# Sample-side top-256 key selection split over two partition halves with list exchange and threshold mask; prompt bias mask signalled per row block

A Trainium2 kernel in raw Bass, reviewed for correctness before it was run.

## The reference

~~~python
import math
import functools
import jax
import jax.numpy as jnp
from jax import lax
import numpy as np
D_MODEL = 1024
BATCH = 1
SEQ = 512
DEPTH = 1
DEC_BATCH = 8
DEC_SEQ = 8
PAST_LEN = 2048
PAGE_SIZE = 128
N_HEADS = 8
HEAD_DIM = 128
HD_ATT = N_HEADS * HEAD_DIM
ATT_SCALE = HEAD_DIM ** -0.5
N_IDX_HEADS = 8
IDX_DIM = 64
IDX_SCALE = IDX_DIM ** -0.5 * N_IDX_HEADS ** -0.5
TOPK_MAX = 256
Q_BLOCK = 32
N_BUCKETS = 32
MAX_DISTANCE = 128
CHUNK = 128
SG_GROUPS = 8
SG_GROUP_DIM = 128
D_SG = SG_GROUPS * SG_GROUP_DIM
D_FF = 2816
CONV_W = 3
EPS = 1e-6
IN_SPLIT_SIZES = (HD_ATT, HD_ATT, HD_ATT, N_IDX_HEADS * IDX_DIM, N_IDX_HEADS, IDX_DIM, D_SG, D_SG, D_MODEL, D_MODEL)
W_IN_COLS = sum(IN_SPLIT_SIZES)
kernel_name = 'hybrid_dsa_gmlp_convffn_step'
def rmsnorm(x, g):
    xf = x.astype(jnp.float32)
    y = xf * lax.rsqrt(jnp.mean(xf * xf, axis=-1, keepdims=True) + EPS)
    return (y * g.astype(jnp.float32)).astype(x.dtype)
def rel_bucket(dist):
    n = jnp.maximum(dist, 0)
    max_exact = N_BUCKETS // 2
    nf = jnp.maximum(n, max_exact).astype(jnp.float32)
    large = max_exact + (jnp.log(nf / max_exact) / math.log(MAX_DISTANCE / max_exact)
                         * (N_BUCKETS - max_exact)).astype(jnp.int32)
    return jnp.where(n < max_exact, n, jnp.minimum(large, N_BUCKETS - 1))
def project(xn, w_in):
    B, T, _ = xn.shape
    h = xn @ w_in
    offs = np.cumsum(IN_SPLIT_SIZES)[:-1].tolist()
    q, k, v, iq, iw, ik, su, sv, ga, gb = jnp.split(h, offs, axis=-1)
    return (q.reshape(B, T, N_HEADS, HEAD_DIM), k.reshape(B, T, N_HEADS, HEAD_DIM),
            v.reshape(B, T, N_HEADS, HEAD_DIM), iq.reshape(B, T, N_IDX_HEADS, IDX_DIM),
            iw, ik, su, sv, ga, gb)
def dsa_select(iq, iw, ik, q_pos, topk):
    rel = jax.nn.relu(jnp.einsum('bthd,bsd->bths', iq, ik).astype(jnp.float32))
    score = jnp.einsum('bths,bth->bts', rel, iw.astype(jnp.float32)) * IDX_SCALE
    key_pos = jnp.arange(ik.shape[1], dtype=jnp.int32)
    score = jnp.where(key_pos[None, None, :] <= q_pos[None, :, None], score, -jnp.inf)
    _, idx = lax.top_k(score, topk)
    valid = idx <= q_pos[None, :, None]
    return idx, valid
def dsa_attend(q, k_sel, v_sel, idx, valid, q_pos, rel_bias):
    B, T = q.shape[:2]
    logits = jnp.einsum('bthd,btkhd->bthk', q, k_sel).astype(jnp.float32) * ATT_SCALE
    bias = rel_bias[rel_bucket(q_pos[None, :, None] - idx)]
    logits = logits + jnp.swapaxes(bias, -1, -2).astype(jnp.float32)
    logits = jnp.where(valid[:, :, None, :], logits, -jnp.inf)
    p = jax.nn.softmax(logits, axis=-1).astype(v_sel.dtype)
    out = jnp.einsum('bthk,btkhd->bthd', p, v_sel)
    return out.reshape(B, T, HD_ATT)
def dsa_prompt(q, k, v, iq, iw, ik, rel_bias):
    B, S = q.shape[:2]
    topk = min(TOPK_MAX, S // 4)
    gather = jax.vmap(lambda rows, ids: rows[ids])
    def block(i):
        s0 = i * Q_BLOCK
        qb = lax.dynamic_slice_in_dim(q, s0, Q_BLOCK, axis=1)
        iqb = lax.dynamic_slice_in_dim(iq, s0, Q_BLOCK, axis=1)
        iwb = lax.dynamic_slice_in_dim(iw, s0, Q_BLOCK, axis=1)
        q_pos = s0 + jnp.arange(Q_BLOCK, dtype=jnp.int32)
        idx, valid = dsa_select(iqb, iwb, ik, q_pos, topk)
        return dsa_attend(qb, gather(k, idx), gather(v, idx), idx, valid, q_pos, rel_bias)
    out = lax.map(block, jnp.arange(S // Q_BLOCK, dtype=jnp.int32))
    return jnp.swapaxes(out, 0, 1).reshape(B, S, HD_ATT)
def dsa_sample(q, k, v, iq, iw, ik, cache_k, cache_v, cache_idx_k, page_table, rel_bias):
    DB, DS = q.shape[:2]
    past = page_table.shape[1] * PAGE_SIZE
    topk = min(TOPK_MAX, (past + DS) // 4)
    ik_past = cache_idx_k[page_table].reshape(DB, past, IDX_DIM)
    ik_all = jnp.concatenate([ik_past.astype(ik.dtype), ik], axis=1)
    q_pos = past + jnp.arange(DS, dtype=jnp.int32)
    idx, valid = dsa_select(iq, iw, ik_all, q_pos, topk)
    is_past = (idx < past)[..., None, None]
    pidx = jnp.minimum(idx, past - 1)
    phys = jax.vmap(lambda pt, ids: pt[ids])(page_table, pidx // PAGE_SIZE)
    slot = pidx % PAGE_SIZE
    nidx = jnp.clip(idx - past, 0, DS - 1)
    gather = jax.vmap(lambda rows, ids: rows[ids])
    k_sel = jnp.where(is_past, cache_k[phys, slot].astype(k.dtype), gather(k, nidx))
    v_sel = jnp.where(is_past, cache_v[phys, slot].astype(v.dtype), gather(v, nidx))
    return dsa_attend(q, k_sel, v_sel, idx, valid, q_pos, rel_bias)
def spatial_gating(su, sv, g, w_s, b):
    B, T, _ = su.shape
    u = jax.nn.gelu(su)
    v = rmsnorm(jax.nn.gelu(sv), g)
    n_chunks = -(-T // CHUNK)
    pad = n_chunks * CHUNK - T
    vc = jnp.pad(v, ((0, 0), (0, pad), (0, 0))).reshape(B, n_chunks, CHUNK, SG_GROUPS, SG_GROUP_DIM)
    causal = jnp.tril(jnp.ones((CHUNK, CHUNK), dtype=bool))
    w_causal = jnp.where(causal[None], w_s, 0).astype(vc.dtype)
    s = jnp.einsum('gts,bcsgd->bctgd', w_causal, vc) + b.T[:, :, None]
    s = s.reshape(B, n_chunks * CHUNK, D_SG)[:, :T]
    return u * s, v
def conv_ffn(xn, conv_state, w_up, conv_w, conv_b, w_down):
    T = xn.shape[1]
    h = xn @ w_up
    hp = jnp.concatenate([conv_state.astype(h.dtype), h], axis=1)
    c = conv_b
    for j in range(CONV_W):
        c = c + conv_w[j] * hp[:, j:j + T]
    gate, val = jnp.split(c, 2, axis=-1)
    return (jax.nn.silu(gate) * val) @ w_down, hp[:, T:]
def trunk_layer(x, conv_state, attend, norm_mix_g, w_in, sg_norm_g, sg_w_s, sg_b, w_branch_a, w_branch_b,
                w_out, norm_ffn_g, w_up, ffn_conv_w, ffn_conv_b, w_down):
    xn = rmsnorm(x, norm_mix_g)
    q, k, v, iq, iw, ik, su, sv, ga, gb = project(xn, w_in)
    o_a = attend(q, k, v, iq, iw, ik)
    o_b, sg_v = spatial_gating(su, sv, sg_norm_g, sg_w_s, sg_b)
    merged = jax.nn.sigmoid(ga) * (o_a @ w_branch_a) + jax.nn.sigmoid(gb) * (o_b @ w_branch_b)
    x = x + merged @ w_out
    h, new_conv = conv_ffn(rmsnorm(x, norm_ffn_g), conv_state, w_up, ffn_conv_w, ffn_conv_b, w_down)
    return x + h, (k, v, ik, new_conv, sg_v)
def setup_inputs(seed: int = 0) -> dict:
    key = jax.random.key(seed)
    ks = jax.random.split(key, 24)
    f32 = jnp.float32
    n_pages = PAST_LEN // PAGE_SIZE
    n_used = DEC_BATCH * n_pages
    n_phys = n_used + n_used // 4
    def nrm(k, shape, scale=1.0):
        return jax.random.normal(k, shape, f32) * scale
    page_table = jax.random.permutation(ks[6], n_phys)[:n_used].reshape(DEC_BATCH, n_pages).astype(jnp.int32)
    return {
        'x_prompt': nrm(ks[0], (BATCH, SEQ, D_MODEL)),
        'x_sample': nrm(ks[1], (DEC_BATCH, DEC_SEQ, D_MODEL)),
        'cache_k': nrm(ks[2], (DEPTH, n_phys, PAGE_SIZE, N_HEADS, HEAD_DIM)),
        'cache_v': nrm(ks[3], (DEPTH, n_phys, PAGE_SIZE, N_HEADS, HEAD_DIM)),
        'cache_idx_k': nrm(ks[4], (DEPTH, n_phys, PAGE_SIZE, IDX_DIM)),
        'state_ffn_conv': nrm(ks[5], (DEPTH, DEC_BATCH, CONV_W - 1, 2 * D_FF)),
        'page_table': page_table,
        'rel_bias': nrm(ks[7], (N_BUCKETS, N_HEADS), 0.5),
        'norm_mix_g': 1.0 + nrm(ks[8], (DEPTH, D_MODEL), 0.05),
        'w_in': nrm(ks[9], (DEPTH, D_MODEL, W_IN_COLS), D_MODEL ** -0.5),
        'sg_norm_g': 1.0 + nrm(ks[10], (DEPTH, D_SG), 0.05),
        'sg_w_s': nrm(ks[11], (DEPTH, SG_GROUPS, CHUNK, CHUNK), CHUNK ** -0.5),
        'sg_b': 1.0 + nrm(ks[12], (DEPTH, SG_GROUPS, CHUNK), 0.05),
        'w_branch_a': nrm(ks[13], (DEPTH, HD_ATT, D_MODEL), HD_ATT ** -0.5),
        'w_branch_b': nrm(ks[14], (DEPTH, D_SG, D_MODEL), D_SG ** -0.5),
        'w_out': nrm(ks[15], (DEPTH, D_MODEL, D_MODEL), D_MODEL ** -0.5),
        'norm_ffn_g': 1.0 + nrm(ks[16], (DEPTH, D_MODEL), 0.05),
        'w_up': nrm(ks[17], (DEPTH, D_MODEL, 2 * D_FF), D_MODEL ** -0.5),
        'ffn_conv_w': nrm(ks[18], (DEPTH, CONV_W, 2 * D_FF), CONV_W ** -0.5),
        'ffn_conv_b': nrm(ks[19], (DEPTH, 2 * D_FF), 0.01),
        'w_down': nrm(ks[20], (DEPTH, D_FF, D_MODEL), D_FF ** -0.5),
        'norm_final_g': 1.0 + nrm(ks[21], (D_MODEL,), 0.05),
    }
def reference(x_prompt, x_sample, cache_k, cache_v, cache_idx_k, state_ffn_conv, page_table, rel_bias,
              norm_mix_g, w_in, sg_norm_g, sg_w_s, sg_b, w_branch_a, w_branch_b, w_out, norm_ffn_g,
              w_up, ffn_conv_w, ffn_conv_b, w_down, norm_final_g):
    yp, ys = x_prompt, x_sample
    kp_l, vp_l, ikp_l, cp_l = [], [], [], []
    ks_l, vs_l, iks_l, cs_l, sgs_l = [], [], [], [], []
    for l in range(DEPTH):
        lw = (norm_mix_g[l], w_in[l], sg_norm_g[l], sg_w_s[l], sg_b[l], w_branch_a[l], w_branch_b[l],
              w_out[l], norm_ffn_g[l], w_up[l], ffn_conv_w[l], ffn_conv_b[l], w_down[l])
        attend_p = functools.partial(dsa_prompt, rel_bias=rel_bias)
        attend_s = functools.partial(dsa_sample, cache_k=cache_k[l], cache_v=cache_v[l],
                                     cache_idx_k=cache_idx_k[l], page_table=page_table, rel_bias=rel_bias)
        conv0 = jnp.zeros((yp.shape[0], CONV_W - 1, 2 * D_FF), yp.dtype)
        yp, (kp, vp, ikp, cp, _) = trunk_layer(yp, conv0, attend_p, *lw)
        ys, (k_s, v_s, ik_s, c_s, sg_s) = trunk_layer(ys, state_ffn_conv[l], attend_s, *lw)
        kp_l.append(kp); vp_l.append(vp); ikp_l.append(ikp); cp_l.append(cp)
        ks_l.append(k_s); vs_l.append(v_s); iks_l.append(ik_s); cs_l.append(c_s); sgs_l.append(sg_s)
    y_prompt = rmsnorm(yp, norm_final_g)
    y_sample = rmsnorm(ys, norm_final_g)
    return (y_prompt, y_sample,
            jnp.stack(kp_l), jnp.stack(vp_l), jnp.stack(ikp_l), jnp.stack(cp_l),
            jnp.stack(ks_l), jnp.stack(vs_l), jnp.stack(iks_l), jnp.stack(cs_l), jnp.stack(sgs_l))
_drawn_inputs = setup_inputs
def setup_inputs(seed=0):
    import zlib
    import numpy as np
    out = dict(_drawn_inputs(seed))
    spreads = {}
    factors = {'sg_b': 3.138, 'ffn_conv_b': 8.0}
    for name, (base, spread) in spreads.items():
        noise = np.random.default_rng([zlib.crc32(name.encode()), seed]).standard_normal(out[name].shape)
        drawn = base * np.exp(spread * noise) if base else spread * noise
        out[name] = jnp.asarray(drawn.astype(out[name].dtype))
    for name, factor in factors.items():
        out[name] = (out[name] * factor).astype(out[name].dtype)
    return out
~~~

## The kernel before

This version passed the check below.

Parts that the change does not touch are left out, as marked.

~~~python
import math
from contextlib import ExitStack
import numpy as np
import concourse.bass as bass
from concourse import mybir
F32 = mybir.dt.float32
F32R = mybir.dt.float32r
I32 = mybir.dt.int32
ALU = mybir.AluOpType
ACT = mybir.ActivationFunctionType
AX_X = mybir.AxisListType.X
P = 128
D = 1024
KT = D // P
TP = 512
NB_, NS = 8, 8
TS = NB_ * NS
T = TP + TS
HALF = T // 2
R = 5
H, HD = 8, 128
IDX = 64
PAGE, NPAGES = 128, 16
PAST = PAGE * NPAGES
NKEY = PAST + NS
NPG = NPAGES + 1
NCOL = NPG * PAGE
FF = 2816
FB = FF // P
TOPK_P, TOPK_S = 128, 256
EPS = 1e-6
ATT_SCALE = HD ** -0.5
IDX_SCALE = IDX ** -0.5 * 8 ** -0.5
NEG = -float(2 ** 120)
MARK = -3.4028234663852886e38
ARENA = 16512
BIASW = 384
COL = dict(q=0, k=1024, v=2048, iq=3072, iw=3584, ik=3592, su=3656, sv=4680, ga=5704, gb=6728)
SP_OFF = [0, 128, 384, 768]
SP_COLS = 1280
_CONST = [('ident', 128), ('newcausal', 8), ('newblock', 64), ('caus', 128), ('bd', 64), ('rep', 64),
          ('swap', 128), ('dup', 128), ('selp', 512), ('selT', 256), ('hmask', 8), ('bucket', BIASW), ('lane', 8)]
KEPT = 6
# ... lines 44 to 47 left out
NCONST = _at
NKEPT = sum(w for _, w in _CONST[:KEPT])
def shape_constants():
    c = np.zeros((P, NCONST), np.float32)
    def put(name, a):
        o, w = COFF[name]
        a = np.asarray(a, np.float32).reshape(a.shape[0], -1)
        c[:a.shape[0], o:o + w] = a
    eye = np.eye(P)
    put('ident', eye)
    put('swap', np.roll(eye, 64, axis=1))
    dup = np.zeros((72, P))
    for m in range(P):
        dup[m % 64, m] = 1
    put('dup', dup)
    selp = np.zeros((NB_, NS, 4, 2, H, NS))
    for b in range(NB_):
        for t in range(NS):
            selp[b, t, b // 2, b % 2, :, t] = 1
    put('selp', selp.reshape(TS, -1))
    put('selT', selp.transpose(3, 4, 5, 2, 0, 1).reshape(P, -1))
    hm = np.zeros((2, H, NS, H))
    for h in range(H):
        hm[:, h, :, h] = 1
    put('hmask', hm.reshape(P, H))
    t = np.arange(NS)
    put('newcausal', np.where(t[None, :] <= np.tile(t, NB_)[:, None], 0.0, NEG))
    b = np.repeat(np.arange(NB_), NS)
    put('newblock', np.where(b[:, None] == b[None, :], 0.0, NEG))
    put('bd', (b[:, None] == b[None, :]).astype(np.float32))
    i = np.arange(P)
    put('caus', np.where(i[None, :] <= i[:, None], 0.0, NEG))
    put('rep', (t[:, None] == np.tile(t, NB_)[None, :]).astype(np.float32))
    hot = np.zeros((32, BIASW))
    for x in range(BIASW):
        n = max(255 - x, 0)
        bk = n if n < 16 else min(16 + int(math.log(n / 16) / math.log(128 / 16) * 16), 31)
        hot[bk, x] = 1
    put('bucket', hot)
    put('lane', np.tile(2 * (i % 32)[:, None], (1, 8)))
    return c
def hybrid_kernel(nc, x_prompt, x_sample, cache_k, cache_v, cache_idx_k, state_ffn_conv, page_table, rel_bias,
# ... lines 90 to 92 left out
                  k_sample, v_sample, ik_sample, conv_sample, sgv_sample):
    n_phys = cache_k.shape[1]
    bias_scr = nc.dram_tensor("bias_scratch", (P, H, BIASW), F32, kind="Internal").ap()
    mask_scr = nc.dram_tensor("mask_scratch", (TS, NCOL), F32, kind="Internal").ap()
    sv_scr = nc.dram_tensor("sv_scratch", (R, P, D), F32, kind="Internal").ap()
    side_scr = {k: nc.dram_tensor(f"{k}_scratch", (P, KT, T), F32, kind="Internal").ap() for k in ('ga', 'gb', 'su')}
    x_scr = [nc.dram_tensor(f"x_scratch{i}", (P, KT, T), F32, kind="Internal").ap() for i in range(2)]
# ... lines 100 to 113 left out
    single, pair = Singles(4), Pairs()
    def rows(*cs):
        return [('sv', c, r) for c in cs for r in range(R)]
    side = ([('ga', c) for c in range(8)] + [('gb', c) for c in range(4)] + rows(0, 1)
# ... lines 118 to 236 left out
    NW, NH = 3, 2
# ... lines 238 to 262 left out
    DOWN = [(0, 0), (1, 0), (0, 1), (1, 1)] + [(c, kh) for c in range(2, 8) for kh in range(2)]
# ... lines 264 to 266 left out
    with ctx:
        def at(name, off, words, dt=F32, rows=P):
            return nc.alloc_sbuf_tensor_at(name, [rows, words], dt, offset=ARENA + 4 * off)
        def blocks(a, n):
            return a.rearrange("p (n c) -> p n c", n=n)
        BLK = KT * T
# ... lines 273 to 287 left out
        ST = at("ST", o_st, 120)
        VT = at("VT", o_vt, 200)
        ones = at("ones", o_ones, P)
        PTAB = at("PTAB", o_ptab, NB_ * NPAGES, I32, 1)
        CST = at("CST", o_cst, NCONST)
        NBr = blocks(at("NBr", o_nbr, 272)[:, :], 2)
        W = [at(f"W{i}", o_w + 2048 * i, 2048) for i in range(NW)]
        WL = [at(f"WL{i}", o_w + 2048 * i, 2048, F32R) for i in range(NW)]
        WH = [at(f"WH{i}", o_wh + 2048 * i, 2048, F32R) for i in range(NH)]
        R1 = at("R1", o_r1, 9728)
        R2 = at("R2", o_r2, 4608)
        SR = at("SR", o_sr, NCOL)
        R3 = at("R3", o_r3, 7424)
        RB = at("RB", o_rb, 2048)
        IKWT = blocks(at("IKWT", o_ikw, 360)[:, :], 5)
        IWS = blocks(at("IWS", o_ikw + 360, 40)[:, :], 5)
        KROW = at("KROW", o_ikw + 400, 32, I32)
        PROW = at("PROW", o_rb, 32, I32)
# ... lines 306 to 321 left out
        GAT = blocks(at("GAT", o_xl, BLK)[:, :], KT)
        GBT = blocks(at("GBT", o_xh, BLK)[:, :], KT)
# ... lines 324 to 326 left out
        SQ = [blocks(at(f"SQ{i}", o, BLK)[:, :], KT) for i, o in enumerate((o_xh, o_r1, o_x))]
        YN = SQ[2]
        xT = [xT0, xT1, xT2]
        oaT, obT, mT = oa.whole, ob.whole, mg.whole
        NG = 18
        GA = [[at(f"G{i}{s}", o, 2 * T * n, d) for i, (o, n) in enumerate(((o_r1, NG), (o_xh, FB - NG)))]
              for s, d in (("", F32), ("_hilo", F32R))]
        o_conv = o_r1 + 2 * T * NG
        CV = at("CV", o_conv, 4752)
        RSF = at("RSF", o_conv + 4752, T)
        STH = at("STH", o_tmp, 1496)
        STG = at("STG", o_tmp, 2 * T)
        KNEW = blocks(STG[:, 0:512], H)
        stage = [STG[:, T * i:T * i + T] for i in range(2)]
        def gated(f, part):
            g, i = (0, f) if f < NG else (1, f - NG)
            return GA[1][g][:, 2 * T * i + T * part:2 * T * i + T * part + T]
        def gated_whole(f):
            g, i = (0, f) if f < NG else (1, f - NG)
            return GA[0][g][:, 2 * T * i + T:2 * T * i + 2 * T]
        def const(name, rows=P):
            o, w = COFF[name]
            return CST[0:rows, o:o + w]
        ident = const('ident')
        XL = blocks(R1[:, 0:5120], 5)
        BV = blocks(R1[:, 5120:8192], H)
        RBB = blocks(R1[0:32, 8192:9216], H)
        VR = blocks(R1[:, 9216:9472], 2)
        RBT = R1[0:32, 9472:9480]
        iqT = blocks(R2[:, 0:2304], 4)
        IKW = R2[:, 2304:2880]
        IKPAD = blocks(R2[:, 2880:3904], 2)
        MS = R3[:, 0:SP_COLS]
        IQB = blocks(R3[:, 1280:1792], 4)
        IQSW = blocks(R3[:, 1792:2048], 4)
        IKN = [R3[:, 2048 + 512 * i:2560 + 512 * i].rearrange("p (j a d) -> p j a d", j=4, a=2) for i in range(4)]
        IKT = [R3[:, 4096 + 512 * i:4608 + 512 * i] for i in range(2)]
        RL = [R3[:, 5120 + 512 * i:5632 + 512 * i] for i in range(2)]
        RL2 = [R3[:, 6144 + 512 * i:6656 + 512 * i] for i in range(2)]
        SWM = blocks(R3[:, 7168:7424], 4)
        IKNEW = blocks(ST[:, 0:32], 4)
        RLN = ST[:, 32:64]
        TMP32 = blocks(ST[:, 64:96], 4)
        IWC = ST[:, 96:100]
        MAX8 = ST[0:TS, 0:8]
        MAX8P = ST[:, 100:108]
        M8 = ST[0:TS, 16:24]
        RS = [SR[:, 0:T], RSF[:, :], RSF[:, :]]
        S = SR[0:TS, :]
        BT = blocks(RB[:, 0:2048], H)
        qT = blocks(R2[:, :], H)
        V = blocks(R1[:, 0:4096], 4)
        kT = blocks(R1[:, 4096:8704], H)
        Vn = R1[:, 8704:9728]
        MB = R3[:, 1280:2560]
        L = [R3[:, 2560 + 1280 * i:3840 + 1280 * i] for i in range(2)]
        PT = blocks(R3[:, 5120:7168], 4)
        KO = [R3[:, 5120 + 1024 * i:6144 + 1024 * i] for i in range(2)]
        ring = [R1[:, 1024 * i:1024 * i + 1024] for i in range(8)]
        LS = blocks(R2[:, 0:2 * NCOL], 2)
        OS = [blocks(R2[:, 256 * i:256 * i + 256], 2) for i in range(2)]
        MG = SR
        QN = blocks(R1[:, 8192:8704], H)
        NBd = [R2[:, 4352:4608], at("NBd1", o_ikw, 256)[:, :]]
        PTs = R3[:, 0:2 * NCOL].rearrange("p (g k c) -> p g k c", g=2, k=NPG)
        QB = R3[:, 4352:6400].rearrange("p (g h j c) -> p g h j c", g=2, h=H, j=4)
        kTn = blocks(R3[:, 6400:7424], H)
        KH = [R1[:, 2048 * i:2048 * i + 2048] for i in range(4)]
        KTB = [blocks(a, 2) for a in (RB[:, 0:2048], R3[:, 0:2048], R3[:, 2048:4096])]
        SV = blocks(R1[:, 4608:9728], 5)
        SG = R3[:, 0:1024]
        SB = blocks(R3[:, 1024:2048], 8)
        WS = blocks(R3[:, 2048:3072], 8)
        WT = blocks(R3[:, 3072:4096], 8)
        BD = blocks(R3[0:TS, 4096:4608], 8)
        TMPS = [SR[:, 576 * i:576 * i + 576] for i in range(2)]
        JUNK = SR[:, 1152:2176]
        HPb = [[CV[:, 594 * (2 * i + k):594 * (2 * i + k) + 594] for k in range(2)] for i in range(2)]
        CB = [[CV[:, 2376 + 592 * (2 * i + k):2968 + 592 * (2 * i + k)] for k in range(2)] for i in range(2)]
        SRAW = blocks(R1[:, 5760:6528], 6)
        STT_ = STH[:, 0:704]
        HCP = STH[:, 704:792]
        HCS = STH[:, 792:1496]
        CO = blocks(RB[:, 0:896], 7)
        YO = blocks(R1[:, 0:1024 * R], R)
        MX = [ST[:, 24 + 16 * i:28 + 16 * i] for i in range(2)]
        NM = [ST[:, 28 + 16 * i:32 + 16 * i] for i in range(2)]
        SU = [ST[:, 32 + 16 * i:36 + 16 * i] for i in range(2)]
        RC = [ST[:, 36 + 16 * i:40 + 16 * i] for i in range(2)]
        SS = ST[:, 60:65]
        PEAKS = blocks(ST[:, 112:118], 2)
        PS = ctx.enter_context(nc.psum_tensor("PS", [P, 8, 512], F32))
        sems = {}
        def S_(name):
            if name not in sems:
                sems[name] = ctx.enter_context(nc.semaphore(name))
# ... lines 423 to 432 left out
        def bank(*n):
            return PS[:, 4 + single.slots[n][1], :]
        def pbank(*n):
            return PS[:, 2 * pair.slots[n][0]:2 * pair.slots[n][0] + 2, :]
        def ptile(*n):
# ... lines 438 to 491 left out
        POOL_SPLITS = ('k', 'v')
# ... lines 493 to 545 left out
        def _(sp):
# ... lines 547 to 636 left out
            load_chunk(('wa', 3))
            sp.dma_start(SG, bass.AP(sg_norm_g.tensor, 0, [[0, P], [1, 1024]])).then_inc(S_("sg_in"), 16)
            sp.dma_start(SB, bass.AP(sg_b.tensor, 0, [[0, P], [1, 1024]]).rearrange("p (g t) -> p g t", g=8))\
                .then_inc(S_("sg_in"), 16)
# ... lines 641 to 686 left out
        def _(pool):
# ... lines 688 to 697 left out
            pool.wait_ge(S_("rb_in"), 16)
            pool.tensor_copy(RBB, RBT[:, :, None].broadcast_to([32, H, P])).then_inc(S_("rbb_set"), 1)
            pool.wait_ge(S_("rbb_set"), 1)
            pool.wait_ge(S_("x_in4"), 16)
# ... lines 702 to 712 left out
            pool.wait_ge(S_("bias_out"), 16)
            pool.dma_start(BT, bass.AP(bias_scr.tensor, 127, [[H * BIASW - 1, P], [BIASW, H], [1, 256]]))\
                .then_inc(S_("bt_in"), 16)
            for g in range(2):
                for j in range(4):
                    for b in range(4):
                        pool.dma_start(NBr[32 * j + 8 * b:32 * j + 8 * b + 8, g, :],
                                       bass.AP(bias_scr.tensor, 127 + (4 * g + j) * BIASW,
                                               [[H * BIASW - 1, 8], [1, 136]])).then_inc(S_("nbr_in"), 16)
            drained(pool, 'ikw')
            drained(pool, 'iqsw')
            for a in range(2):
                rows = slice(64 * a, 64 * a + 64)
                d = IQB[rows, :, 64 * a:64 * a + 64].rearrange("p q (m e t) -> p q m e t", m=4, e=2)
                o = iqT[rows, :, TP:T].rearrange("p m (q u t) -> p q m u t", q=4, u=2)[:, :, :, a, :]
                w = IQSW[rows, :, :].rearrange("p m (q u t) -> p q m u t", q=4, u=2)[:, :, :, a, :]
                link(pool.tensor_copy(d[:, :, :, a, :], o))
                link(pool.tensor_copy(d[:, :, :, 1 - a, :], w))
            pool.memset(ST[:, 110:111], 0.0).then_inc(S_("iqb_ready"), 1)
            pool.wait_ge(S_("iw_ready"), 1)
            pool.dma_start(ik_prompt[0, 0].rearrange("(r p) d -> p r d", p=P), IKWT[:, 0:4, 0:64])\
# ... lines 734 to 740 left out
                split_low(pool, 'k', i)
            split_low(pool, 'v', 0)
            for r in range(R):
                drained(pool, 'kt', r, 1)
                drained(pool, 'kt', r, 0)
                dst = (k_prompt[0, 0, P * r:P * r + P].rearrange("p h d -> p (h d)") if r < 4
                       else k_sample[0].rearrange("b s h d -> (b s) (h d)"))
                pool.dma_start(dst, KO[r % 2][0:width(r), :]).then_inc(S_(f"k_stored{r % 2}"), 16)
            def bias_mask(h):
                if h:
                    drained(pool, 'pl', h - 1, 3)
                pool.tensor_tensor(MB[:, 0:128], MS[:, 0:128], BT[:, h, 128:256], ALU.add)
                for r in range(1, 4):
                    o = SP_OFF[r] + P * (r - 1)
                    if r > 1:
                        pool.tensor_scalar(MB[:, SP_OFF[r]:o], MS[:, SP_OFF[r]:o], BT[:, h, 0:1], None, ALU.add)
                    last = pool.tensor_tensor(MB[:, o:o + 256], MS[:, o:o + 256], BT[:, h, :], ALU.add)
                last.then_inc(S_("bias_mask_ready"), 1)
            pool.wait_ge(S_("prompt_mask"), 3)
            pool.wait_ge(S_("bt_in"), 16)
            bias_mask(0)
            for i in range(1, 4):
                split_low(pool, 'v', i)
            drained(pool, 'v', 3, 4)
            pool.dma_start(v_prompt[0, 0].rearrange("(r p) h d -> p r (h d)", p=P), V).then_inc(S_("v_stored"), 16)
            pool.dma_start(v_sample[0].rearrange("b s h d -> (b s) (h d)"), Vn[0:TS, :]).then_inc(S_("v_stored"), 16)
            for h in range(1, H):
                bias_mask(h)
            pool.wait_ge(S_("k_stored0"), 48)
            pool.wait_ge(S_("k_stored1"), 32)
            filled(pool, 'pl', H - 1, 3)
            link(pool.tensor_copy(KNEW, kT[:, :, TP:T]))
            link(pool.tensor_copy(QN, qT[:, :, TP:T]))
            load_keys(pool, 0, 0)
# ... lines 775 to 780 left out
            link(pool.memset(kTn[:, :, TS:P], 0.0))
            link(pool.tensor_copy(kTn[:, :, 0:TS], KNEW))
            pool.memset(ST[0:1, 110:111], 0.0).then_inc(S_("new_keys_ready"), 1)
            pool.wait_ge(S_("sample_queries"), 1)
            pool.wait_ge(S_("nbr_in"), 16 * 32)
            pool.wait_ge(S_("stored_pool"), 32)
            for g in range(2):
                pool.tensor_scalar(NBd[g][:, 0:128], NBr[:, g, 0:128], NBr[:, g, 0:1], None, ALU.subtract)
                pool.tensor_scalar(NBd[g][:, 128:192].rearrange("p (b t) -> p b t", b=8),
                                   NBr[:, g, None, 128:136].broadcast_to([P, 8, 8]), NBr[:, g, 0:1], None,
                                   ALU.subtract)
                pool.memset(NBd[g][:, 192:256], 0.0).then_inc(S_("new_bias"), 1)
# ... lines 793 to 795 left out
            for j in range(4):
                pool.dma_start(MG[32 * j:32 * j + 32, :], mask_scr[32:64, :]).then_inc(S_("mask_in1"), 16)
            for n in range(2 * NPAGES):
                load_keys(pool, 1, n)
# ... lines 800 to 805 left out
            for g in range(8):
                drained(pool, 'sgs', g)
                pool.tensor_tensor(obT[:, g, :], obT[:, g, :], TMPS[g % 2], ALU.mult).then_inc(S_("ob_whole"), 1)
            for c in range(8):
                drained(pool, 'wb', c)
# ... lines 811 to 846 left out
        def _(pe):
# ... lines 848 to 953 left out
            for p in range(4):
                last = pe.matmul(bank('iwrep')[:, 8 * p:8 * p + 8], const('selp', TS)[:, P * p:P * p + P],
                                 IWS[0:TS, 4, :], start=True, stop=True)
            done(last, 'iwrep')
# ... lines 958 to 965 left out
            for s in range(18):
# ... lines 967 to 975 left out
                    drained(pe, 't', s - 1)
                    claim(pe, 's1', s - 1)
                    done(pe.matmul(bank('s1', s - 1), IQB[:, (s - 1) % 4, :], IKT[(s - 1) % 2], start=True, stop=True),
                         's1', s - 1)
                if s >= 2:
                    kc, p = (s - 2) // 4, (s - 2) % 4
                    drained(pe, 's1', s - 2)
                    if p == 0:
                        claim(pe, 'ss', kc)
                    last = pe.matmul(pbank('ss', kc)[0:TS, 0, :], SWM[:, p, :], RL2[(s - 2) % 2],
                                     start=(p == 0), stop=(p == 3))
                    if p == 3:
                        done(last, 'ss', kc)
                    else:
                        last.then_inc(S_("heads_summed"), 1)
                if s % 2 == 1 and s < 16:
                    column_tile('q', s // 2)
            drained(pe, 'ikd1')
            claim(pe, 's1n')
            for p in range(4):
                last = pe.matmul(bank('s1n')[:, 8 * p:8 * p + 8], IQB[:, p, :], IKNEW[:, p, :], start=True, stop=True)
            done(last, 's1n')
            drained(pe, 's1n')
            claim(pe, 'ssn')
            for p in range(4):
                last = pe.matmul(pbank('ssn')[0:TS, 0, 0:8], SWM[:, p, :], RLN[:, 8 * p:8 * p + 8],
                                 start=(p == 0), stop=(p == 3))
            done(last, 'ssn')
            for c in range(8):
                column_tile('k', c)
            drained(pe, 'k', 7)
            for r in range(R):
                for q in range(2):
                    claim(pe, 'kt', r, q)
                    for i in range(4):
# ... lines 1011 to 1013 left out
            def prompt_logits(h):
                for r in range(4):
                    claim(pe, 'pl', h, r)
                    done(pe.matmul(bank('pl', h, r)[:, 0:P * (r + 1)], qT[:, h, P * r:P * r + P],
                                   kT[:, h, 0:P * (r + 1)], start=True, stop=True), 'pl', h, r)
            for c in range(4):
                if c == 3:
# ... lines 1021 to 1196 left out
        def _(act):
# ... lines 1198 to 1270 left out
            for s in range(18):
# ... lines 1272 to 1276 left out
                if 1 <= s < 17:
                    filled(act, 's1', s - 1)
                    if s >= 3:
                        kc, p = (s - 3) // 4, (s - 3) % 4
                        if p == 3:
                            filled(act, 'ss', kc)
                        else:
                            act.wait_ge(S_("heads_summed"), 3 * kc + p + 1)
                    act.activation(RL2[(s - 1) % 2], bank('s1', s - 1), ACT.Relu).then_inc(drains('s1', s - 1), 1)
                if s % 2 == 1 and s < 16:
                    query(s // 2)
            filled(act, 's1n')
            act.activation(RLN, bank('s1n')[:, 0:32], ACT.Relu).then_inc(drains('s1n'), 1)
            act.wait_ge(S_("bias_out"), 16)
            for c in range(8):
# ... lines 1292 to 1300 left out
                                   ACT.Copy).then_inc(drains('kt', r, q), 1)
            def prompt_exp(h):
                act.wait_ge(S_("max_ready"), h + 1)
                for r in range(4):
                    n, o = P * (r + 1), SP_OFF[r]
                    last = act.activation(L[h % 2][:, o:o + n], L[h % 2][:, o:o + n], ACT.Exp,
                                          bias=NM[h % 2][:, r:r + 1], accum_out=SU[h % 2][:, r:r + 1])
                last.then_inc(S_("exp_done"), 1)
            for c in range(4):
                if c == 3:
                    after('v', 3, 0)
                    prompt_exp(0)
                for r in range(R):
                    if c < 3:
                        after('v', c, r)
                    filled(act, 'v', c, r)
                    dst = V[:, r, 256 * c:256 * c + 256] if r < 4 else Vn[0:TS, 256 * c:256 * c + 256]
                    act.activation(dst, pbank('v', c, r)[0:width(r), 0, 0:256], ACT.Copy).then_inc(drains('v', c, r), 1)
            for h in range(H + 1):
                if h:
# ... lines 1321 to 1334 left out
            act.wait_ge(S_("queries_cleared"), 1)
            for G in range(2):
                for bb in range(4):
                    for j in range(4):
                        t = TP + 32 * G + 8 * bb
                        last = act.activation(QB[32 * bb:32 * bb + 32, G, :, j, 8 * bb:8 * bb + 8],
                                              qT[32 * j:32 * j + 32, :, t:t + 8], ACT.Copy)
            last.then_inc(S_("sample_queries"), 1)
            act.wait_ge(S_("sample_mask"), 1)
            act.dma_start(mask_scr, S).then_inc(S_("mask_out"), 16)
            act.wait_ge(S_("new_keys_ready"), 1)
            sides('start')
            act.wait_ge(S_("mask_out"), 16)
            for j in range(4):
                act.dma_start(MG[32 * j:32 * j + 32, :], mask_scr[0:32, :]).then_inc(S_("mask_in0"), 16)
            for G in range(2):
                for kp in range(NPAGES):
                    sides('K', G, kp)
                act.wait_ge(S_("sample_max"), G + 1)
                for g in range(2):
                    act.activation(LS[:, g, :], LS[:, g, :], ACT.Exp, bias=NM[0][:, g:g + 1],
                                   accum_out=SU[0][:, g:g + 1]).then_inc(S_("sample_exp"), 1)
                sides('softmax', G)
                for q in range(5):
# ... lines 1359 to 1437 left out
        def _(dve):
# ... lines 1439 to 1452 left out
            def normalise(i, gcol):
                for a in range(2):
                    filled(dve, 'rms', i, a)
                    dve.tensor_scalar(halves(RS[i])[:, a, :], bank('rms', i, a)[:, 0:HALF], 1.0 / D, EPS,
                                      ALU.mult, ALU.add).then_inc(drains('rms', i, a), 1)
                dve.wait_ge(S_("rms_root"), i + 1)
                link(dve.reciprocal(RS[i], RS[i]))
                def whole(k):
                    dst = YN if i == 2 else (xn1, xn2)[i].whole
                    dve.scalar_tensor_tensor(dst[:, k, :], xT[i][:, k, :], VT[:, gcol + k:gcol + k + 1], RS[i],
                                             ALU.mult, ALU.mult).then_inc(S_("xn_whole"), 1)
                for k in range(KT):
                    whole(k)
# ... lines 1466 to 1499 left out
            dve.tensor_scalar(IWS[:, 0:4, :], IKWT[:, 0:4, 64:72], IDX_SCALE, None, ALU.mult)
            dve.tensor_scalar(IWS[0:TS, 4, :], IKWT[0:TS, 4, 64:72], IDX_SCALE, None, ALU.mult)\
                .then_inc(S_("iw_ready"), 1)
            filled(dve, 'iwrep')
            dve.tensor_tensor(TMP32, blocks(bank('iwrep')[:, 0:32], 4),
                              const('hmask')[:, None, :].broadcast_to([P, 4, 8]), ALU.mult).then_inc(drains('iwrep'), 1)
            drained(dve, 'iwrep')
            link(dve.tensor_reduce(IWC, TMP32, AX_X, ALU.add))
            for p in range(4):
                last = dve.tensor_scalar(SWM[:, p, :], const('selT')[:, TS * p:TS * p + TS], IWC[:, p:p + 1], None,
                                         ALU.mult)
            last.then_inc(S_("swm_ready"), 1)
            def prompt_best(r):
                n, o = P * (r + 1), SP_OFF[r]
                for k in range(TOPK_P // 8):
                    link(dve.max(MAX8P, MS[:, o:o + n]))
                    link(dve.match_replace(MS[:, o:o + n], MAX8P, MS[:, o:o + n], MARK))
                dve.tensor_scalar(MS[:, o:o + n], MS[:, o:o + n], MARK, NEG, ALU.not_equal, ALU.mult)\
                    .then_inc(S_("prompt_mask"), 1)
            k = 0
            for r in range(1, 4):
                n, o = P * (r + 1), SP_OFF[r]
                for h in range(H):
                    drained(dve, 'ps', r, h)
                    if h == 0:
                        dve.tensor_scalar(MS[:, o:o + n], RL[k % 2][:, 0:n], IWS[:, r, h:h + 1], None, ALU.mult)\
                            .then_inc(S_("relu_used"), 1)
                    else:
                        dve.wait_ge(S_("relu_used"), k)
                        dve.scalar_tensor_tensor(MS[:, o:o + n], RL[k % 2][:, 0:n], IWS[:, r, h:h + 1],
                                                 MS[:, o:o + n], ALU.mult, ALU.add).then_inc(S_("relu_used"), 1)
                    k += 1
                dve.wait_ge(S_("relu_used"), k)
                link(dve.tensor_tensor(MS[:, o + P * r:o + n], MS[:, o + P * r:o + n], const('caus'), ALU.add))
            after('ikw')
            after('q', 0)
            prompt_best(1)
            for kc in range(4):
                filled(dve, 'ss', kc)
                dve.tensor_copy(S[:, 512 * kc:512 * kc + 512], pbank('ss', kc)[0:TS, 0, :]).then_inc(drains('ss', kc), 1)
                if kc < 3:
                    after('q', 2 * kc + 2)
                if kc < 2:
                    prompt_best(kc + 2)
            filled(dve, 'ssn')
            dve.tensor_tensor(S[:, PAST:NKEY], pbank('ssn')[0:TS, 0, 0:8], const('newcausal', TS), ALU.add)\
                .then_inc(drains('ssn'), 1)
            drained(dve, 'ssn')
            rounds = [TOPK_S // 8]
            def sample_best(n):
                for _ in range(min(n, rounds[0])):
                    rounds[0] -= 1
                    link(dve.max(MAX8, S[:, 0:NKEY]))
                    link(dve.match_replace(S[:, 0:NKEY], MAX8, S[:, 0:NKEY], MARK))
            sample_best(22)
            def prompt_max(h):
                dve.wait_ge(S_("bias_mask_ready"), h + 1)
                for r in range(4):
                    n, o = P * (r + 1), SP_OFF[r]
                    filled(dve, 'pl', h, r)
                    dve.tensor_tensor_reduce(out=L[h % 2][:, o:o + n], in0=bank('pl', h, r)[:, 0:n], in1=MB[:, o:o + n],
                                             scale=1.0, scalar=MARK, op0=ALU.add, op1=ALU.max,
                                             accum_out=MX[h % 2][:, r:r + 1]).then_inc(drains('pl', h, r), 1)
                drained(dve, 'pl', h, 3)
                dve.tensor_scalar(NM[h % 2], MX[h % 2], -1.0, None, ALU.mult).then_inc(S_("max_ready"), 1)
            prompt_max(0)
            sample_best(2)
            for h in range(H):
                dve.wait_ge(S_("exp_done"), h + 1)
                link(dve.reciprocal(RC[h % 2], SU[h % 2]))
                for r in range(4):
                    n, o = P * (r + 1), SP_OFF[r]
                    dve.tensor_scalar(L[h % 2][:, o:o + n], L[h % 2][:, o:o + n], RC[h % 2][:, r:r + 1], None, ALU.mult)\
                        .then_inc(S_("probs_ready"), 1)
                if h + 1 < H:
                    prompt_max(h + 1)
                if h == 4:
                    split_low(dve, *side_chunks[0])
                sample_best(1)
            sample_best(TOPK_S)
            link(dve.tensor_scalar(M8, S[:, PAST:NKEY], MARK, NEG, ALU.not_equal, ALU.mult))
            dve.tensor_scalar(S[:, 0:PAST], S[:, 0:PAST], MARK, NEG, ALU.not_equal, ALU.mult)
            dve.memset(S[:, PAST + TS:NCOL], NEG)
            dve.tensor_tensor(S[:, PAST:PAST + TS].rearrange("p (b t) -> p b t", b=8),
                              const('newblock', TS).rearrange("p (b t) -> p b t", b=8),
                              M8[:, None, :].broadcast_to([TS, 8, 8]), ALU.add).then_inc(S_("sample_mask"), 1)
            def splits(*place):
                for tile in side_at.get(place, ()):
                    after(*tile)
            splits('start')
            for G in range(2):
                def logits(kp):
                    filled(dve, 'kl', G, kp)
                    for g in range(2):
                        out, mask = LS[:, g, P * kp:P * kp + P], MG[:, P * kp:P * kp + P]
# ... lines 1595 to 1640 left out
                link(dve.tensor_reduce(MX[0][:, 0:2], PEAKS, AX_X, ALU.max))
                dve.tensor_scalar(NM[0][:, 0:2], MX[0][:, 0:2], -1.0, None, ALU.mult).then_inc(S_("sample_max"), 1)
                splits('softmax', G)
                dve.wait_ge(S_("sample_exp"), 2 * G + 2)
# ... lines 1645 to 1664 left out
            for c in range(8):
# ... lines 1666 to 1675 left out
                if c == 5:
                    dve.tensor_scalar(SS, SS, 1.0 / D, EPS, ALU.mult, ALU.add).then_inc(S_("sv_mean"), 1)
                if c == 6:
                    dve.wait_ge(S_("sv_root"), 1)
# ... lines 1680 to 1690 left out
            dve.tensor_tensor(BD.rearrange("p g (b t) -> p g b t", b=8),
                              bank('bd')[0:TS, 0:64].rearrange("p (g t) -> p g t", g=8)[:, :, None, :]
                              .broadcast_to([TS, 8, 8, 8]),
                              const('bd', TS).rearrange("p (b t) -> p b t", b=8)[:, None, :, :]
                              .broadcast_to([TS, 8, 8, 8]), ALU.mult).then_inc(drains('bd'), 1)
            drained(dve, 'bd')
            dve.memset(ST[0:1, 111:112], 0.0).then_inc(S_("bd_ready"), 1)
            for g in range(8):
                filled(dve, 'sg', g)
                if g >= 2:
                    dve.wait_ge(S_("ob_whole"), g - 1)
                dve.tensor_tensor(blocks(TMPS[g % 2][:, 0:TP], 4), blocks(bank('sg', g), 4),
                                  SB[:, g, None, :].broadcast_to([P, 4, P]), ALU.add).then_inc(drains('sg', g), 1)
                filled(dve, 'sgs', g)
                dve.tensor_tensor(blocks(TMPS[g % 2][:, TP:T], 8), blocks(bank('sgs', g)[:, 0:TS], 8),
                                  SB[:, g, None, 0:8].broadcast_to([P, 8, 8]), ALU.add).then_inc(drains('sgs', g), 1)
                if g:
                    low(ob, g - 1, "ob_high", g, "ob_split")
# ... lines 1709 to 1741 left out
            for f in range(FB):
                for k in range(2):
# ... lines 1744 to 1746 left out
                    dve.wait_ge(S_("tap2_done"), 2 * f + k + 1)
                    link(dve.scalar_tensor_tensor(cb, hp[:, 1:593], VT[:, 68 + fb:69 + fb], cb, ALU.mult, ALU.add))
                    dve.scalar_tensor_tensor(cb, hp[:, 0:592], VT[:, 24 + fb:25 + fb], cb, ALU.mult, ALU.add)\
                        .then_inc(S_("taps_done"), 1)
                dve.wait_ge(S_("silu_done"), f + 1)
# ... lines 1752 to 1754 left out
                a, (cg, cv) = gated_whole(f), CB[f % 2]
                dve.tensor_tensor(a[:, 0:TP], cg[:, 0:TP], cv[:, 0:TP], ALU.mult)
                dve.tensor_tensor(blocks(a[:, TP:T], 8), window(cg), window(cv), ALU.mult).then_inc(S_("act_whole"), 1)
                if f:
                    gated_low(f - 1)
# ... lines 1760 to 1772 left out
                            dve.tensor_copy(CO[:, 1:4, :], blocks(bank('ho', 0)[:, 128:512], 3)).then_inc(drains('ho', 0), 1)
                        else:
                            dve.tensor_copy(CO[:, 4:6, :], blocks(bank('ho', 1)[:, 0:256], 2))
                            dve.tensor_copy(CO[0:64, 6, :], bank('ho', 1)[0:64, 256:384]).then_inc(drains('ho', 1), 1)
            normalise(2, 16)
            for r in range(R):
                filled(dve, 'y', r, 1)
                dve.tensor_copy(YO[0:width(r), r, 512:1024], bank('y', r, 1)[0:width(r)])\
                    .then_inc(drains('y', r, 1), 1)
def by_rest(a):
    return a.rearrange("p (k r) -> p r k", r=4)
def window(c):
    return bass.AP(c.tensor, c.offset + 514, [c.ap[0], [10, 8], [1, 8]])
_INS = ['x_prompt', 'x_sample', 'cache_k', 'cache_v', 'cache_idx_k', 'state_ffn_conv', 'page_table', 'rel_bias',
        'norm_mix_g', 'w_in', 'sg_norm_g', 'sg_w_s', 'sg_b', 'w_branch_a', 'w_branch_b', 'w_out', 'norm_ffn_g',
        'w_up', 'ffn_conv_w', 'ffn_conv_b', 'w_down', 'norm_final_g']
_OUTS = [(1, TP, D), (NB_, NS, D), (1, 1, TP, H, HD), (1, 1, TP, H, HD), (1, 1, TP, IDX), (1, 1, 2, 2 * FF),
         (1, NB_, NS, H, HD), (1, NB_, NS, H, HD), (1, NB_, NS, IDX), (1, NB_, 2, 2 * FF), (1, NB_, NS, D)]
def kernel(**inputs):
    import concourse.bacc as _bacc
# ... lines 1793 to 1795 left out
    for name in _INS:
        a = np.ascontiguousarray(inputs[name])
        arrays[f"in_{name}"] = a
        args.append(nc.dram_tensor(f"in_{name}", a.shape, mybir.dt.from_np(a.dtype), kind="ExternalInput").ap())
    c = shape_constants()
    arrays["in_consts"] = c
    args.append(nc.dram_tensor("in_consts", c.shape, F32, kind="ExternalInput").ap())
    for i, shape in enumerate(_OUTS):
        args.append(nc.dram_tensor(f"out_{i}", shape, F32, kind="ExternalOutput").ap())
# ... lines 1805 to 1808 left out
~~~

## The change

The sample scores used 64 partitions and 2056 columns. The change puts keys 0–1023 on partitions 0–63 and the remaining keys on 64–127, so each max/match_replace round covers 1032 columns on all lanes. Each half extracts its 256 best values, two DMAs swap the lists, and a reversed pairwise maximum gives the 256th value. The mask comes from comparing scores with that value, and a running count admits ties in index order. The prompt bias mask is also released block by block, so GpSimd and VectorE overlap more closely.

~~~diff
--- before.py
+++ after.py
@@ -24,8 +24,9 @@
 PAST = PAGE * NPAGES
 NKEY = PAST + NS
 NPG = NPAGES + 1
 NCOL = NPG * PAGE
+HKEY = PAST // 2 + NS
 FF = 2816
 FB = FF // P
 TOPK_P, TOPK_S = 128, 256
 EPS = 1e-6
@@ -70,11 +71,11 @@
     for h in range(H):
         hm[:, h, :, h] = 1
     put('hmask', hm.reshape(P, H))
     t = np.arange(NS)
-    put('newcausal', np.where(t[None, :] <= np.tile(t, NB_)[:, None], 0.0, NEG))
+    put('newcausal', np.where(t[None, :] <= np.tile(t, 2 * NB_)[:, None], 0.0, NEG))
     b = np.repeat(np.arange(NB_), NS)
-    put('newblock', np.where(b[:, None] == b[None, :], 0.0, NEG))
+    put('newblock', np.tile(np.where(b[:, None] == b[None, :], 0.0, NEG), (2, 1)))
     put('bd', (b[:, None] == b[None, :]).astype(np.float32))
     i = np.arange(P)
     put('caus', np.where(i[None, :] <= i[:, None], 0.0, NEG))
     put('rep', (t[:, None] == np.tile(t, NB_)[None, :]).astype(np.float32))
@@ -335,9 +336,9 @@
         CV = at("CV", o_conv, 4752)
         RSF = at("RSF", o_conv + 4752, T)
         STH = at("STH", o_tmp, 1496)
         STG = at("STG", o_tmp, 2 * T)
-        KNEW = blocks(STG[:, 0:512], H)
+        KNEW = blocks(STG[:, 128:640], H)
         stage = [STG[:, T * i:T * i + T] for i in range(2)]
         def gated(f, part):
             g, i = (0, f) if f < NG else (1, f - NG)
             return GA[1][g][:, 2 * T * i + T * part:2 * T * i + T * part + T]
@@ -367,13 +368,15 @@
         IKNEW = blocks(ST[:, 0:32], 4)
         RLN = ST[:, 32:64]
         TMP32 = blocks(ST[:, 64:96], 4)
         IWC = ST[:, 96:100]
-        MAX8 = ST[0:TS, 0:8]
         MAX8P = ST[:, 100:108]
-        M8 = ST[0:TS, 16:24]
+        M8 = ST[TS:P, 16:24]
+        EDGE, ABOVE, EQUAL, ALLOWED, SECOND = (ST[:, i:i + 1] for i in range(5))
         RS = [SR[:, 0:T], RSF[:, :], RSF[:, :]]
-        S = SR[0:TS, :]
+        S, S1 = SR[:, 0:HKEY], SR[:, NCOL - HKEY:NCOL]
+        MASK = SR[:, 0:NCOL - 1024]
+        BEST, OTHER = STG[:, 640:896], STG[:, 896:1152]
         BT = blocks(RB[:, 0:2048], H)
         qT = blocks(R2[:, :], H)
         V = blocks(R1[:, 0:4096], 4)
         kT = blocks(R1[:, 4096:8704], H)
@@ -746,17 +749,19 @@
                 dst = (k_prompt[0, 0, P * r:P * r + P].rearrange("p h d -> p (h d)") if r < 4
                        else k_sample[0].rearrange("b s h d -> (b s) (h d)"))
                 pool.dma_start(dst, KO[r % 2][0:width(r), :]).then_inc(S_(f"k_stored{r % 2}"), 16)
             def bias_mask(h):
-                if h:
-                    drained(pool, 'pl', h - 1, 3)
-                pool.tensor_tensor(MB[:, 0:128], MS[:, 0:128], BT[:, h, 128:256], ALU.add)
-                for r in range(1, 4):
+                for r in range(4):
+                    if h:
+                        drained(pool, 'pl', h - 1, r)
                     o = SP_OFF[r] + P * (r - 1)
                     if r > 1:
                         pool.tensor_scalar(MB[:, SP_OFF[r]:o], MS[:, SP_OFF[r]:o], BT[:, h, 0:1], None, ALU.add)
-                    last = pool.tensor_tensor(MB[:, o:o + 256], MS[:, o:o + 256], BT[:, h, :], ALU.add)
-                last.then_inc(S_("bias_mask_ready"), 1)
+                    if r == 0:
+                        last = pool.tensor_tensor(MB[:, 0:128], MS[:, 0:128], BT[:, h, 128:256], ALU.add)
+                    else:
+                        last = pool.tensor_tensor(MB[:, o:o + 256], MS[:, o:o + 256], BT[:, h, :], ALU.add)
+                    last.then_inc(S_("bias_mask_ready"), 1)
             pool.wait_ge(S_("prompt_mask"), 3)
             pool.wait_ge(S_("bt_in"), 16)
             bias_mask(0)
             for i in range(1, 4):
@@ -981,9 +986,9 @@
                     kc, p = (s - 2) // 4, (s - 2) % 4
                     drained(pe, 's1', s - 2)
                     if p == 0:
                         claim(pe, 'ss', kc)
-                    last = pe.matmul(pbank('ss', kc)[0:TS, 0, :], SWM[:, p, :], RL2[(s - 2) % 2],
+                    last = pe.matmul(pbank('ss', kc)[TS * (kc // 2):TS * (kc // 2) + TS, 0, :], SWM[:, p, :], RL2[(s - 2) % 2],
                                      start=(p == 0), stop=(p == 3))
                     if p == 3:
                         done(last, 'ss', kc)
                     else:
@@ -997,9 +1002,9 @@
             done(last, 's1n')
             drained(pe, 's1n')
             claim(pe, 'ssn')
             for p in range(4):
-                last = pe.matmul(pbank('ssn')[0:TS, 0, 0:8], SWM[:, p, :], RLN[:, 8 * p:8 * p + 8],
+                last = pe.matmul(pbank('ssn')[TS:P, 0, 0:8], SWM[:, p, :], RLN[:, 8 * p:8 * p + 8],
                                  start=(p == 0), stop=(p == 3))
             done(last, 'ssn')
             for c in range(8):
                 column_tile('k', c)
@@ -1306,8 +1311,13 @@
                     last = act.activation(L[h % 2][:, o:o + n], L[h % 2][:, o:o + n], ACT.Exp,
                                           bias=NM[h % 2][:, r:r + 1], accum_out=SU[h % 2][:, r:r + 1])
                 last.then_inc(S_("exp_done"), 1)
             for c in range(4):
+                if c == 1:
+                    act.wait_ge(S_("best_lists"), 1)
+                    for i in range(2):
+                        act.dma_start(OTHER[TS * i:TS * i + TS, :], BEST[TS * (1 - i):TS * (1 - i) + TS, :])\
+                            .then_inc(S_("other_lists"), 16)
                 if c == 3:
                     after('v', 3, 0)
                     prompt_exp(0)
                 for r in range(R):
@@ -1340,12 +1350,13 @@
                         last = act.activation(QB[32 * bb:32 * bb + 32, G, :, j, 8 * bb:8 * bb + 8],
                                               qT[32 * j:32 * j + 32, :, t:t + 8], ACT.Copy)
             last.then_inc(S_("sample_queries"), 1)
             act.wait_ge(S_("sample_mask"), 1)
-            act.dma_start(mask_scr, S).then_inc(S_("mask_out"), 16)
+            act.dma_start(mask_scr[:, 0:1024], MASK[0:TS, 0:1024]).then_inc(S_("mask_out"), 16)
+            act.dma_start(mask_scr[:, 1024:NCOL], MASK[TS:P, :]).then_inc(S_("mask_out"), 16)
             act.wait_ge(S_("new_keys_ready"), 1)
             sides('start')
-            act.wait_ge(S_("mask_out"), 16)
+            act.wait_ge(S_("mask_out"), 32)
             for j in range(4):
                 act.dma_start(MG[32 * j:32 * j + 32, :], mask_scr[0:32, :]).then_inc(S_("mask_in0"), 16)
             for G in range(2):
                 for kp in range(NPAGES):
@@ -1535,36 +1546,60 @@
             after('q', 0)
             prompt_best(1)
             for kc in range(4):
                 filled(dve, 'ss', kc)
-                dve.tensor_copy(S[:, 512 * kc:512 * kc + 512], pbank('ss', kc)[0:TS, 0, :]).then_inc(drains('ss', kc), 1)
+                rows, o = slice(TS * (kc // 2), TS * (kc // 2) + TS), 512 * (kc % 2)
+                dve.tensor_copy(S[rows, o:o + 512], pbank('ss', kc)[rows, 0, :]).then_inc(drains('ss', kc), 1)
                 if kc < 3:
                     after('q', 2 * kc + 2)
                 if kc < 2:
                     prompt_best(kc + 2)
             filled(dve, 'ssn')
-            dve.tensor_tensor(S[:, PAST:NKEY], pbank('ssn')[0:TS, 0, 0:8], const('newcausal', TS), ALU.add)\
+            dve.tensor_tensor(S[TS:P, 1024:HKEY], pbank('ssn')[TS:P, 0, 0:8], const('newcausal')[TS:P, :], ALU.add)\
                 .then_inc(drains('ssn'), 1)
+            dve.memset(SECOND, 0.0)
+            dve.memset(SECOND[TS:P, :], 1.0)
+            link(dve.memset(S[0:TS, 1024:HKEY], MARK))
             drained(dve, 'ssn')
-            rounds = [TOPK_S // 8]
-            def sample_best(n):
-                for _ in range(min(n, rounds[0])):
-                    rounds[0] -= 1
-                    link(dve.max(MAX8, S[:, 0:NKEY]))
-                    link(dve.match_replace(S[:, 0:NKEY], MAX8, S[:, 0:NKEY], MARK))
-            sample_best(22)
+            for i in range(TOPK_S // 8):
+                rest, eight = S1 if i else S, BEST[:, 8 * i:8 * i + 8]
+                if i < TOPK_S // 8 - 1:
+                    link(dve.max(eight, rest))
+                    link(dve.match_replace(S1, eight, rest, MARK))
+                else:
+                    dve.max(eight, rest).then_inc(S_("best_lists"), 1)
+            def sample_mask():
+                both = STG[:, 640:1152]
+                dve.wait_ge(S_("other_lists"), 32)
+                link(dve.tensor_tensor(S1[:, 0:TOPK_S], BEST, backwards(OTHER), ALU.max))
+                link(dve.tensor_reduce(EDGE, S1[:, 0:TOPK_S], AX_X, ALU.min))
+                link(dve.tensor_scalar(S1[:, 0:2 * TOPK_S], both, EDGE, 0.0, ALU.is_gt, ALU.add, accum_out=ABOVE))
+                link(dve.tensor_scalar(S1[:, 0:TOPK_S], OTHER, EDGE, 0.0, ALU.is_equal, ALU.add, accum_out=EQUAL))
+                link(dve.scalar_tensor_tensor(ALLOWED, EQUAL, SECOND, ABOVE, ALU.mult, ALU.add))
+                link(dve.tensor_scalar(ALLOWED, ALLOWED, -1.0, float(TOPK_S), ALU.mult, ALU.add))
+                link(dve.tensor_scalar(S1, S, EDGE, None, ALU.is_equal))
+                link(dve.tensor_tensor_scan(S1, S1, S, 0.0, ALU.add, ALU.bypass))
+                link(dve.tensor_scalar(S1, S1, ALLOWED, None, ALU.is_le))
+                link(dve.scalar_tensor_tensor(S1, S, EDGE, S1, ALU.is_equal, ALU.mult))
+                link(dve.scalar_tensor_tensor(S1, S, EDGE, S1, ALU.is_gt, ALU.add))
+                link(dve.tensor_scalar(M8, S1[TS:P, 1024:HKEY], 0.0, NEG, ALU.is_equal, ALU.mult))
+                link(dve.tensor_scalar(MASK[:, 0:1024], S1[:, 0:1024], 0.0, NEG, ALU.is_equal, ALU.mult))
+                dve.memset(MASK[TS:P, 1024 + TS:], NEG)
+                dve.tensor_tensor(MASK[TS:P, 1024:1024 + TS].rearrange("p (b t) -> p b t", b=8),
+                                  const('newblock')[TS:P, :].rearrange("p (b t) -> p b t", b=8),
+                                  M8[:, None, :].broadcast_to([TS, 8, 8]), ALU.add).then_inc(S_("sample_mask"), 1)
             def prompt_max(h):
-                dve.wait_ge(S_("bias_mask_ready"), h + 1)
                 for r in range(4):
                     n, o = P * (r + 1), SP_OFF[r]
+                    dve.wait_ge(S_("bias_mask_ready"), 4 * h + r + 1)
                     filled(dve, 'pl', h, r)
                     dve.tensor_tensor_reduce(out=L[h % 2][:, o:o + n], in0=bank('pl', h, r)[:, 0:n], in1=MB[:, o:o + n],
                                              scale=1.0, scalar=MARK, op0=ALU.add, op1=ALU.max,
                                              accum_out=MX[h % 2][:, r:r + 1]).then_inc(drains('pl', h, r), 1)
                 drained(dve, 'pl', h, 3)
                 dve.tensor_scalar(NM[h % 2], MX[h % 2], -1.0, None, ALU.mult).then_inc(S_("max_ready"), 1)
             prompt_max(0)
-            sample_best(2)
+            sample_mask()
             for h in range(H):
                 dve.wait_ge(S_("exp_done"), h + 1)
                 link(dve.reciprocal(RC[h % 2], SU[h % 2]))
                 for r in range(4):
@@ -1574,16 +1609,8 @@
                 if h + 1 < H:
                     prompt_max(h + 1)
                 if h == 4:
                     split_low(dve, *side_chunks[0])
-                sample_best(1)
-            sample_best(TOPK_S)
-            link(dve.tensor_scalar(M8, S[:, PAST:NKEY], MARK, NEG, ALU.not_equal, ALU.mult))
-            dve.tensor_scalar(S[:, 0:PAST], S[:, 0:PAST], MARK, NEG, ALU.not_equal, ALU.mult)
-            dve.memset(S[:, PAST + TS:NCOL], NEG)
-            dve.tensor_tensor(S[:, PAST:PAST + TS].rearrange("p (b t) -> p b t", b=8),
-                              const('newblock', TS).rearrange("p (b t) -> p b t", b=8),
-                              M8[:, None, :].broadcast_to([TS, 8, 8]), ALU.add).then_inc(S_("sample_mask"), 1)
             def splits(*place):
                 for tile in side_at.get(place, ()):
                     after(*tile)
             splits('start')
@@ -1778,8 +1805,11 @@
             for r in range(R):
                 filled(dve, 'y', r, 1)
                 dve.tensor_copy(YO[0:width(r), r, 512:1024], bank('y', r, 1)[0:width(r)])\
                     .then_inc(drains('y', r, 1), 1)
+def backwards(a):
+    n = a.shape[-1]
+    return bass.AP(a.tensor, a.offset + n - 1, [a.ap[0], [-1, n]])
 def by_rest(a):
     return a.rearrange("p (k r) -> p r k", r=4)
 def window(c):
     return bass.AP(c.tensor, c.offset + 514, [c.ap[0], [10, 8], [1, 8]])
~~~

## The check

The check is the build for the chip, then a run in the instruction-level simulator with its race detector on. The run must end, and the outputs must be finite and agree with the reference within bounds. The ways it can end:

A. it passes
B. a data race: two accesses to the same memory (SBUF, PSUM or DRAM) that nothing orders, a PSUM bank conflict among them
C. a semaphore race: a wait that different increments can meet, or an increment or clear that is not ordered with a wait and can change what the wait sees
D. deadlock or hang: instructions wait on each other for ever, whether the build finds the cycle, the simulator stops, or the run times out
E. NaN or inf turns up in an output or on the way
F. wrong values: finite, but they differ from the reference by more than the check allows
G. a read of memory that was never written or still holds another tile's data, or an access out of bounds
H. the build refuses the kernel: no space, an operand or instruction that the hardware rules do not allow, or a check of the builder such as low-precision accumulation
I. the chip stops the program with an error

## The review, before the run

**Layout of SR.** `S` is columns 0:1032 and `S1` is 1144:2176, so they are disjoint. `MASK` is 0:1152 and overlaps `S1[:, 0:8]`. The only write there is `dve.memset(MASK[TS:P, 1024 + TS:], NEG)`, which follows the linked last read of `S1[:, 0:1024]`. Safe.

**Initialisation.** `ss` 0 and 1 fill rows 0–63, columns 0:1024. `ss` 2 and 3 fill rows 64–127. `ssn` and the `MARK` memset fill 1024:1032. The first `match_replace(S1, eight, rest, MARK)` writes all of `S1`. 32×8 values fill `BEST`, and two DMAs fill `OTHER`. No NaN reads.

**PSUM.** The output at partition 64 with M=64 is a legal column tile. `start=True` clears the quadrants written. VectorE reads the same partitions it writes.

**List exchange.** The last `max` increments `best_lists`. ScalarE waits for 1, then issues two DMAs of 16 each, and VectorE waits for `other_lists` at 32. VectorE needs nothing from ScalarE's later `v` drains before `best_lists`, and `prompt_max(0)` comes after it. No cycle.

**STG reuse.** `BEST`/`OTHER` take 640:1152 and `KNEW` takes 128:640, so they are disjoint. The `stage` buffers now both meet `KNEW`. ScalarE waits for `sample_mask` and `new_keys_ready` before `sides('start')`. If this region overlays early constants such as `selp` or `selT`, their readers precede `filled(dve, 'ssn')`.

**ST reuse.** Columns 0:5 lie in `IKNEW`, whose PE reads end before `ssn`. `M8` at 16:24 stays below `MX` at 24.

**Selection arithmetic.** Both lists descend, so `max(BEST[i], OTHER[255-i])` is the top 256 of the union, and its minimum is the 256th value. Every value above it is in the lists, so `ABOVE` is exact. The first half admits 256 − `ABOVE` ties, and the second also subtracts the first half's ties. If the first list is truncated by ties, the second allowance is zero or negative. This matches lowest-index ties. Counts are exact in fp32.

**Scan.** `tensor_tensor_scan(S1, S1, S, 0.0, ALU.add, ALU.bypass)` is a running sum if bypass keeps the left operand. Writing in place matches the stream order. Whether the builder accepts bypass there, and the −1 step in `backwards`, is not proven by other visible code. The Trainium skill's SBUF page does report VectorE reads with a backwards step.

**Mask to DRAM.** 1024 + 1152 = 2176 columns. Two DMAs of 16 each meet `wait_ge(S_("mask_out"), 32)`. The reload of `MG` follows that wait. The GpSimd reload for G=1 must come after G=0 has consumed `MG`, so it is ordered transitively, though its own wait is in omitted lines.

**Bias mask.** There are four increments per head, and the wait is `4 * h + r + 1`. Blocks 0:128, 128:384, 384:768 and 768:1280 match what VectorE reads. Each rewrite waits for `drained(pool, 'pl', h - 1, r)`, whose increment sits on the instruction that read that block. Safe.

**Constants.** `newcausal` and `newblock` now have 128 rows, widths unchanged. Both are in the kept group.

**Least trust.** `dve.memset(SECOND, 0.0)` is followed by `dve.memset(SECOND[TS:P, :], 1.0)` with no link. Rows 64–127 are written twice on one engine with no semaphore. Every other same-engine overlap visible here is linked. The VectorE page of the Trainium skill documents the unsynchronised hazard for a read after a write. Two writes in one in-order queue land in order, and the later `link` plus `drained` covers the read. A detector that demands a semaphore for write-after-write would object, but I do not expect that.

Chances: A 60%, B 15%, C 3%, D 3%, E 1%, F 6%, G 3%, H 8%, I 1%.

Forecast: A

## The result

The version failed with a data race.

~~~text
RaceCondition: Single-core race (core 0)
WRITE(ST_49) without proper synchronization with prior op WRITE(ST_49) which is DVE instruction #184, but this WRITE is only synchronized with DVE instructions through #182.
Prior Instruction I-19230 : DVE Memset out=[dt.float32@ST_49_set+4:[[120, 128], [1, 1]]] mode=Const constant=0 
Current Instruction I-19231 : DVE Memset out=[dt.float32@ST_49_set+7684:[[120, 64], [1, 1]]] mode=Const constant=1065353216 
~~~

## The repair

A later version passed the same check. Against the failing version:

~~~diff
--- before.py
+++ after.py
@@ -1550,19 +1550,19 @@
                 rows, o = slice(TS * (kc // 2), TS * (kc // 2) + TS), 512 * (kc % 2)
                 dve.tensor_copy(S[rows, o:o + 512], pbank('ss', kc)[rows, 0, :]).then_inc(drains('ss', kc), 1)
                 if kc < 3:
                     after('q', 2 * kc + 2)
                 if kc < 2:
                     prompt_best(kc + 2)
             filled(dve, 'ssn')
             dve.tensor_tensor(S[TS:P, 1024:HKEY], pbank('ssn')[TS:P, 0, 0:8], const('newcausal')[TS:P, :], ALU.add)\
                 .then_inc(drains('ssn'), 1)
-            dve.memset(SECOND, 0.0)
+            dve.memset(SECOND[0:TS, :], 0.0)
             dve.memset(SECOND[TS:P, :], 1.0)
             link(dve.memset(S[0:TS, 1024:HKEY], MARK))
             drained(dve, 'ssn')
             for i in range(TOPK_S // 8):
                 rest, eight = S1 if i else S, BEST[:, 8 * i:8 * i + 8]
                 if i < TOPK_S // 8 - 1:
                     link(dve.max(eight, rest))
                     link(dve.match_replace(S1, eight, rest, MARK))
                 else:
~~~

## Why

The fault is this pair of lines, added before the selection rounds:

`dve.memset(SECOND, 0.0)`
`dve.memset(SECOND[TS:P, :], 1.0)`

`SECOND` is column 4 of `ST`, from `EDGE, ABOVE, EQUAL, ALLOWED, SECOND = (ST[:, i:i + 1] for i in range(5))`. `ST` has 120 words in a row and `TS` is 64. The first memset therefore writes column 4 in partitions 0–127, and the second writes the same column in partitions 64–127. Those 64 words are written twice.

The tool's message matches this word for word. The prior write is `ST_49_set+4:[[120, 128], [1, 1]]` with `constant=0`, which is offset 4 and 128 rows. The current write is `ST_49_set+7684:[[120, 64], [1, 1]]`, and 7684 = 64 × 120 + 4, so it starts at partition 64 in column 4 and covers 64 rows. Its constant 1065353216 is 0x3F800000, the bit pattern of 1.0 in fp32.

Nothing stands between the two. The first memset carries neither a `link` nor an increment, and the second follows it directly. The nearest ordering in the code comes too late: `link(dve.memset(S[0:TS, 1024:HKEY], MARK))` and `drained(dve, 'ssn')` both stand after the second write. The message says the same: the first memset is DVE instruction #184, and the second is ordered only with DVE instructions through #182. The race detector does not count VectorE's program order as an order between two writes of the same bytes.

The repair is one line: `dve.memset(SECOND, 0.0)` becomes `dve.memset(SECOND[0:TS, :], 0.0)`. The zeros now go to partitions 0–63 and the ones to 64–127. The two writes share no byte, so they need no order, and the final contents are the ones intended: 0 for the first half and 1 for the second.

This is a cure and not a silencing, because the conflicting access no longer exists. The only reader of `SECOND`, `link(dve.scalar_tensor_tensor(ALLOWED, EQUAL, SECOND, ABOVE, ALU.mult, ALU.add))`, comes many linked instructions later. The repair has no other changed line.

Linking the first memset, `link(dve.memset(SECOND, 0.0))`, should also satisfy the detector at the price of one wait; that is not run.

Since the repaired version passed the same check, the rest of the change is cleared for that check: the split of `S` and `S1`, the two list DMAs, the reversed access pattern, the in-place scan with `ALU.bypass`, the two mask stores and the per-block `bias_mask_ready` counts.

The body of `link` is not printed. The failing run stopped at this race, so it shows nothing about the values this version would have produced.

## On a chip

Probably only the checker objects: by the model of held Vector instructions in the Trainium skill's VectorE page, the second memset starts in another quadrant of SBUF than the previous output, so it would wait until the first has finished. If the zeros did land last in partitions 64–127, the code shows the harm: the second half would not subtract the first half's ties, and too many keys could pass, but only when scores equal to the 256th value occur in both halves. No chip run is shown.

## The review in hindsight

The review found the exact lines, named them as the place of least trust, and worked out that "Rows 64–127 are written twice on one engine with no semaphore." It then let them go, forecast A and gave B 15%.

The step that went wrong is "Two writes in one in-order queue land in order, and the later `link` plus `drained` covers the read." The first half argues from the engine's behaviour, while the check was a race detector, and its rule for two writes was assumed: "A detector that demands a semaphore for write-after-write would object, but I do not expect that." The second half answers a different pair, the write and the later read. The open pair was write against write, and no line closed it.

Two things pointed the other way before any run. The definition of letter B speaks of two accesses to the same memory that nothing orders, with no exception for two writes or for one engine. The review's own remark, "Every other same-engine overlap visible here is linked", also suggested that the kernel does not rely on program order.

The remaining clearances held as far as this check goes: the repaired version passed with all those lines unchanged.

## What to carry to other kernels

When a change initialises a buffer with a full fill followed by a partial overwrite, compute the rows and columns of both writes. If they overlap, the race detector wants an ordering between them even when both are VectorE instructions, and a wait placed after the second write does not supply it. Writing disjoint pieces removes the need for a wait between two VectorE writes; later readers still have to be ordered after both. An argument from an engine's in-order queue does not close a suspicion when the check demands an explicit order.
